# A change to a kernel

A Trainium2 kernel in raw Bass. Each change is traced through the code before it is run; then its result is given, and at the end why.

## The inputs

From the reference program:

~~~python
D_MODEL = 1024
BATCH = 1
SEQ = 512
DEPTH = 1
HEAD_DIM = 64
RET_HEADS = 8
DSA_HEADS = 8
RET_WIDTH = RET_HEADS * HEAD_DIM
DSA_WIDTH = DSA_HEADS * HEAD_DIM
MIX_WIDTH = RET_WIDTH + DSA_WIDTH
IDX_HEADS = 8
IDX_DIM = 64
TOPK_MAX = 256
RET_CHUNK = 128
Q_BLOCK = 128
D_FF = 2816
CONV_WIDTH = 3
ROPE_THETA = 10000.0
EPS = 1e-6
IN_SIZES = (RET_WIDTH, RET_WIDTH, RET_WIDTH, RET_WIDTH,
            DSA_WIDTH, HEAD_DIM, HEAD_DIM,
            IDX_HEADS * IDX_DIM, IDX_DIM, IDX_HEADS)
IN_WIDTH = 4 * RET_WIDTH + DSA_WIDTH + 2 * HEAD_DIM + IDX_HEADS * IDX_DIM + IDX_DIM + IDX_HEADS
DEPTH_2 = 2
N_A_LAYERS = DEPTH_2 // 2
N_B_LAYERS = DEPTH_2 - N_A_LAYERS
HGRN_EXPAND = 128
HGRN_HEADS = D_MODEL // HGRN_EXPAND
HGRN_DK = HGRN_EXPAND
HGRN_DV = D_MODEL // HGRN_HEADS
HGRN_D_KEY = HGRN_HEADS * HGRN_DK
HGRN_D_VAL = HGRN_HEADS * HGRN_DV
HGRN_CHUNK = 64
NSA_HEADS = 16
NSA_KV_HEADS = 4
NSA_GROUP = NSA_HEADS // NSA_KV_HEADS
N_BRANCH = 3
CMP_BLOCK = 32
def setup_inputs(seed=0):
    out = dict(first_inputs(seed))
    for name, value in second_inputs(seed + 1).items():
        if name != "x":
            out[name + "_2"] = value
    return out
def setup_inputs(seed=0):
    import zlib
    import numpy as np
    out = dict(_drawn_inputs(seed))
    spreads = {}
    factors = {'mix_norm_post': 3.308,
     'ffn_norm_pre': 3.174,
     'ffn_norm_post': 4.669,
     'conv_b': 6.691,
     'ada_b_2': 3.399,
     'norm_mix_2': 8.0,
     'norm_ffn_2': 8.0,
     'hgrn_out_norm_2': 8.0,
     'kv_ada_b_2': 8.0,
     'kv_norm_2': 27.059,
     'nsa_k_norm_2': 25.988,
     'cmp_pos_2': 30.129,
     'nsa_q_norm_2': 27.963}
    for name, (base, spread) in spreads.items():
        noise = np.random.default_rng([zlib.crc32(name.encode()), seed]).standard_normal(out[name].shape)
        drawn = base * np.exp(spread * noise) if base else spread * noise
        out[name] = __import__('jax').numpy.asarray(drawn.astype(out[name].dtype))
    for name, factor in factors.items():
        out[name] = (out[name] * factor).astype(out[name].dtype)
    return out
~~~

## The kernel

This version passes the check below. Parts that the changes do not touch are left out, as marked.

~~~python
from contextlib import ExitStack
import numpy as np
import concourse.bass as bass
from concourse import mybir
F32 = mybir.dt.float32
F32R = mybir.dt.float32r
I8 = mybir.dt.int8
ALU = mybir.AluOpType
ACT = mybir.ActivationFunctionType
AX = mybir.AxisListType.X
P = 128
S = 512
# ... lines 13 to 15 left out
HD = 64
# ... lines 17 to 23 left out
SCALE = HD ** -0.5
# ... lines 25 to 64 left out
def build(nc, io, out):
    ctx = ExitStack()
    with ctx:
# ... lines 68 to 109 left out
        ident = small[:, 0:128]
# ... lines 111 to 124 left out
        names = """ident_in consts_in x_in0 x_in1 x_in2 x_in3 vec_rows_in rows_in out_norm_in cmp_pos_in row_in out_done c_act_done ones_done norm_rms xn_ready
            mod_ready rope_done rope_mul kk_roped ret_tab_in ret_carried ret_scaled decayed rel_used picked ret_square ret_rms mixed_ready p_ready
            pv_done y_rms y_sq act_step dve_step hid_gate hid_done sg_done f_abs f_done logf_done k_done
# ... lines 128 to 132 left out
        bank_use, bank_fills, bank_frees, turn = {}, [0] * 8, [0] * 8, [0]
        def plan_bank(key, bank=None, counted=True):
            if bank is None:
                bank = turn[0]
                turn[0] = (bank + 1) % 8
            assert key not in bank_use, key
            bank_use[key] = (bank, bank_fills[bank], bank_frees[bank])
            bank_fills[bank] += counted
            bank_frees[bank] += 1
        FULL, FREE = bank_full, bank_free
        def open_bank(key):
            b, _, free = bank_use[key]
            if free > 0:
                nc.tensor.wait_ge(FREE[b], free)
            return ps[:, b]
        def filled(eng, key):
            b, fill, _ = bank_use[key]
            eng.wait_ge(FULL[b], fill + 1)
            return ps[:, b]
        def full(key):
            return FULL[bank_use[key][0]]
        def free(key):
            return FREE[bank_use[key][0]]
        def evacuated(eng, key):
            b, _, f = bank_use[key]
            eng.wait_ge(FREE[b], f + 1)
# ... lines 159 to 168 left out
        def unit(key, pieces, release, release_first=None):
# ... lines 170 to 174 left out
        def arrived(eng, key, halves=(0, 1)):
            slot, counts = unit_at[key]
            for h in halves:
                eng.wait_ge(landed[2 * slot + h], counts[h])
            return ring[:, slot]
        def in_halves(sl, rows, width):
            return sl.rearrange("p (h x) -> p h x", h=2)[:, :, 0:rows * width].rearrange("p h (k n) -> p h k n", k=rows)
        def columns(w, c0, n, at=0, width=None):
            width = width or n
            def half(h):
                return (lambda sl: in_halves(sl, 4, width)[:, h, :, at:at + n],
# ... lines 186 to 196 left out
        plan_bank("vec")
        def plan_norm(i):
            for kt in range(KT):
                plan_bank(("xT", i, kt))
        def plan_tok_gemm(name, pieces_of, n_units):
            for u in range(n_units):
                for t in range(NT):
                    plan_bank((name, u, t))
# ... lines 205 to 221 left out
        def plan_piece(key, last_bank=None):
# ... lines 223 to 235 left out
        def plan_ffn(i, w_up, w_down):
            for u in range(FFN_UNITS):
                for j in range(4):
                    plan_bank(("up", i, u, j))
# ... lines 240 to 245 left out
                for m, j in ada_after.get((i, u - 1), []):
                    plan_bank(("ada", m, j))
            for m, j in ada_after.get((i, FFN_UNITS - 1), []):
                plan_bank(("ada", m, j))
            for j in range(8):
                plan_bank(("down", i, j))
# ... lines 252 to 257 left out
                unit(("down", i, g), halves, ("sem", "lo_done", splits[0]), ("sem", "lo_done", splits[0] - n))
                for mj in ada_down.get(i, [])[g:g + 1]:
                    ada_unit(*mj)
            if i in ada_down:
                plan_bank(("ada_columns", i))
        def plan_out(name, w, n_in=KT):
            for kt in range(n_in):
                plan_bank((name, "T", kt))
            plan_gemm(name, w)
        def plan_gemm(name, w):
            for u in range(2):
                for t in range(NT):
                    plan_bank((name, u, t))
# ... lines 271 to 289 stand in the diff
            loads, at = [], 0
            total = sum(n for _, n in P1[name])
            for c0, n in P1[name]:
                loads.append(columns(w_in, c0, n, at, total))
                at += n
            for t in range(NT):
                plan_bank((name, t), 4 * (k % 2) + ((t + 1) % NT if k == 0 else t))
            if k == 0:
                plan_bank("vec2", 7)
            if k and P1_ORDER[k - 1] in ROPED:
                for t in range(NT):
                    plan_bank((P1_ORDER[k - 1], "T", t), 4 * ((k - 1) % 2) + ((t + 1) % NT if k == 1 else t))
            if k == INDEX_UNIT:
                for t in range(1, NT):
                    for h in range(RH):
                        plan_bank(("index", t, h), h % 4)
# ... lines 306 to 310 left out
        for t in range(NT - 1):
            plan_bank(("ret_kv", t), 5 + t)
        for h in range(RH):
            plan_bank(("ret_s", h), h % 4)
        for t in range(NT):
            plan_bank(("ret_o", t), 4 + t)
# ... lines 317 to 329 left out
        for key in H_UNITS:
            name, u = key
            for j in range(4):
                plan_bank((name, u, j), j + (4 if name in ("hf", "hq") and u else 0))
# ... lines 334 to 337 left out
        for lv in range(-1, LEVELS):
            for g in range(PAIRS):
                plan_bank(("lev", lv, g), 4 + 2 * (g % 2))
        for i in range(HH + 3):
            if i < HH:
                for b in range(2):
                    plan_bank(("far", i, b), 2 * (i % 2) + b)
            if 1 <= i <= HH:
                plan_bank(("ho", i - 1), 4 + i % 2)
            if i >= 3:
                plan_bank(("mix2", "T", i - 3), 6 + i % 2)
# ... lines 349 to 357 left out
        for key in N_UNITS:
            name, u = key
            for j in range(4):
                plan_bank((name, u, j))
# ... lines 362 to 374 left out
        for t in range(NT):
            plan_bank(("kT", t))
        for step in PREP:
            if step[0] == "q":
                plan_bank(("nT", step[1], 0))
                plan_bank(("nT", step[1], 1))
            else:
                plan_bank(step if len(step) > 1 else step[0])
# ... lines 383 to 387 left out
        for i in range(len(GROUPS) + 2):
            if i < len(GROUPS):
                plan_bank(("cS", i), i % 4)
            if 1 <= i <= len(GROUPS):
                plan_bank(("cT", i - 1), 4 + i % 2)
            if i >= 2:
                plan_bank(("cO", i - 2), 6 + i % 2)
# ... lines 395 to 485 left out
        vec_at, at = {}, 0
# ... lines 487 to 489 left out
        CONV = 64
# ... lines 491 to 513 left out
        def dsa_unit(i):
# ... lines 515 to 517 left out
            return dict(q=T1["aq"][r, h // 2, t * P:(t + 1) * P], k=T1["kk"][r, 0, 0:n], n=n,
                        bias=strip[:, 3 * P:] if t == 0 else sel_bias[t - 1],
                        v=lambda b: av_tok[:, b], slot=h)
        def nsa_unit(i):
# ... lines 522 to 525 left out
            return dict(q=qr_t[r, kp * 4 + g, t * P:(t + 1) * P], k=k_t[r, 2 * br + kp, 0:n], n=n,
                        bias=strip[:, 3 * P - t * P:],
# ... lines 528 to 530 left out
        neg_max = stat[:, 160:168]
        den = fac[:, 0:16].rearrange("p (j h) -> p j h", j=2)
# ... lines 533 to 599 left out
        def _(pool):
# ... lines 601 to 610 left out
            for i, (name, t) in enumerate([(name, t) for name in ROPED if name != "kk" for t in range(NT)]):
# ... lines 612 to 620 left out
                g.tensor_tensor(o, rope_a[:, n % 2], rope_b[:, n % 2], ALU.add).then_inc(s["rope_done"], 1)
# ... lines 622 to 656 left out
            for i in range(len(NSA_GROUPS)):
# ... lines 658 to 662 left out
                g.tensor_tensor(w, w, n_tmp[:, i % 2], ALU.add).then_inc(s["nsa_added"], 1)
        @block.scalar
        def _(act):
# ... lines 666 to 678 left out
            def x_rms(i, t):
# ... lines 680 to 683 left out
                a.activation(stat[:, 4 + t:5 + t], stat[:, t:t + 1], ACT.Sqrt, scale=1.0 / D, bias=eps[:, :]).then_inc(s["norm_rms"], 1)
# ... lines 685 to 742 left out
            def norm_out(i):
                if i in MIXER_NORM:
# ... lines 745 to 747 left out
                    for kt in range(KT):
# ... lines 749 to 751 left out
                        a.activation(ada_acc[:, kt % 2], p, ACT.Identity, scale=gain[:, kt:kt + 1],
                                     bias=0.0 if shift is None else shift[:, kt:kt + 1]).then_inc(free(("xT", i, kt)), 1)
                    return
                if i in FFN_NORM:
# ... lines 756 to 758 left out
                    for kt in range(KT):
# ... lines 760 to 762 left out
                        a.activation(ftmp[:, kt % 4], p, ACT.Identity, scale=gain[:, kt:kt + 1],
                                     bias=0.0 if shift is None else shift[:, kt:kt + 1]).then_inc(free(("xT", i, kt)), 1)
# ... lines 765 to 767 left out
                for kt in range(KT):
# ... lines 769 to 771 left out
                    a.activation(ada_acc[:, kt % 2], p, ACT.Identity, scale=kv_gain[:, kt:kt + 1], bias=kv_shift[:, kt:kt + 1])\
                        .then_inc(s["kv_staged"], 1)
                    a.activation(q_stage[:, kt], p, ACT.Identity, scale=q_gain[:, kt:kt + 1], bias=q_shift[:, kt:kt + 1])\
                        .then_inc(free(("xT", i, kt)), 1)
            def high(key, src, to=w_hi):
                if key in highs:
                    return
                highs.add(key)
# ... lines 780 to 783 left out
                a.activation(to[:, n % depth, 0:src.shape[-1]], src, ACT.Copy).then_inc(s["hi_done"], 1)
            def out_parts(n, name):
                for kind, i in OUT_STEPS:
                    if kind == "x":
                        p = filled(act, (name, "T", i))
                        a.activation(x_hi[:, i], p, ACT.Copy).then_inc(s["out_hi"], 1)
                    else:
                        if (n, i) == (0, 0):
                            filled(act, ("dsa", "B", NT - 1))
# ... lines 793 to 799 left out
            def up_first(i, u):
                for q in range(4):
                    buf = ftmp[:, 4 * (u % 2) + q]
                    if i == 0:
# ... lines 804 to 809 left out
                        a.activation(buf, p, ACT.Identity, scale=vec[:, CONV + 88 + n:CONV + 89 + n],
                                     bias=vec[:, CONV + 132 + n:CONV + 133 + n]).then_inc(s["conv_pre"], 1)
                    elif q < 2:
# ... lines 813 to 821 left out
            def ffn(i):
# ... lines 823 to 834 left out
                for k in range(2):
                    hid_ready(act, i, 2 * FFN_UNITS - 3)
                    a.activation(hid_parts(k)[0], hid[:, k], ACT.Copy).then_inc(s["hid_hi"], 1)
# ... lines 838 to 842 left out
                for g, (k0, n) in enumerate(down_groups):
                    w = arrived(act, ("down", i, g), (0,))
                    for k in range(k0, k0 + n):
                        if k == k0 + n // 2:
                            arrived(act, ("down", i, g), (1,))
                        high(("down", i, k), in_halves(w, n // 2, PIECE)[:, (k - k0) // (n // 2), (k - k0) % (n // 2)])
                        if k < 2:
                            continue
                        hid_ready(act, i, k)
                        if k == 2:
                            filled(act, ("up", i, FFN_UNITS - 1, 3))
                        if k >= 6:
                            piece_read(act, split_at[("down", i, k - 4)])
# ... lines 856 to 891 stand in the diff
            a.activation(c_act[:, :], vcol("c_2"), ACT.Silu).then_inc(s["c_act_done"], 1)
            def p1_out(k, t):
                name = P1_ORDER[k]
                if name == "rg":
                    p = filled(act, (name, t))
                    a.activation(rg_tok[:, t], p, ACT.Silu).then_inc(free((name, t)), 1)
                    return
                p = filled(act, (name, "T", t))
                if name == "kk":
                    a.activation(T1["kk"][:, :, t * P:(t + 1) * P], p[:, 0:2 * P].rearrange("p (k n) -> p k n", k=2), ACT.Copy)\
                        .then_inc(free((name, "T", t)), 1)
                    return
                a.activation(T1[name][:, :, t * P:(t + 1) * P], p.rearrange("p (k n) -> p k n", k=4), ACT.Copy)\
                    .then_inc(free((name, "T", t)), 1)
# ... lines 906 to 922 left out
            for h in range(RH):
                p = filled(act, ("ret_s", h))
                a.activation(ret_sT[h], p, ACT.Copy).then_inc(free(("ret_s", h)), 1)
            def ret_root(i):
                if 1 <= i <= NT:
                    t = i - 1
                    p = filled(act, ("ret_o", t))
                    a.activation(mixed[:, t, 0:512], p, ACT.Copy).then_inc(s["ret_square"], 1)
                    a.activation(ret_sq[:, t], p, ACT.Square).then_inc(free(("ret_o", t)), 1)
                if i == RH + 7:
                    act.wait_ge(s["ret_rms"], 1)
                    a.activation(stat[:, 64:96], stat[:, 32:64], ACT.Sqrt, scale=1.0 / HD, bias=eps[:, :]).then_inc(s["ret_square"], 1)
# ... lines 935 to 942 left out
            def h_result(key, k):
                name, u = key
                if name != "hf":
                    if k < 4:
# ... lines 947 to 949 left out
                        a.activation(dst, p, ACT.Copy if name == "hi" else ACT.Silu).then_inc(free((name, u, k)), 1)
# ... lines 951 to 958 left out
                elif k == 2:
                    after()
                    step(a.activation(fe, fa, ACT.Exp, scale=-1.0))
                elif k == 3:
                    after()
                    a.activation(fa, fe, ACT.Ln, bias=1.0).then_inc(s["f_abs"], 1)
                elif k == 7:
                    for j in range(4):
                        evacuated(act, ("hf", u, j))
                    a.activation(HK[:, 4 * u:4 * u + 4], HK[:, 4 * u:4 * u + 4], ACT.Exp).then_inc(s["k_done"], 1)
                    a.activation(HG[:, 4 * u:4 * u + 4], HG[:, 4 * u:4 * u + 4], ACT.Exp).then_inc(s["f_done"], 1)
# ... lines 970 to 986 left out
            def ho_squares(h):
                p = filled(act, ("ho", h))
                act.wait_ge(s["ho_gated"], h + 1)
                for t in range(NT):
                    step(a.activation(ada_acc[:, 0, t * P:(t + 1) * P], p[:, t * P:(t + 1) * P], ACT.Square,
                                      accum_out=stat[:, 96 + 4 * h + t:97 + 4 * h + t]))
                after()
                a.activation(stat[:, 128 + 4 * h:132 + 4 * h], stat[:, 96 + 4 * h:100 + 4 * h], ACT.Sqrt, scale=1.0 / P, bias=eps[:, :])\
                    .then_inc(s["ho_rms"], 1)
            for i in range(HH + 3):
                if i < HH:
# ... lines 998 to 1000 left out
                    a.activation(far[:, i % 4, 256:768], p, ACT.Copy).then_inc(free(("far", i, 1)), 1)
# ... lines 1002 to 1005 left out
                if i >= 3:
                    p = filled(act, ("mix2", "T", i - 3))
                    a.activation(x_hi[:, i - 3], p, ACT.Copy).then_inc(s["out_hi"], 1)
# ... lines 1009 to 1017 left out
            def n_result(key, k):
# ... lines 1019 to 1022 left out
                if name == "kvs":
                    a.activation(v_nsa[:, k, u], p[:, 256:512], ACT.Copy).then_inc(s["kvraw"], 1)
                    a.activation(raw[:, k, 16 + 4 * u:20 + 4 * u], p[:, 0:256].rearrange("p (h d) -> p h d", h=4), ACT.Copy)\
# ... lines 1026 to 1028 left out
                ins = a.activation(raw[:, k, 6 * u:6 * u + n], p[:, 0:n * HD].rearrange("p (h d) -> p h d", h=n), ACT.Copy)
                if u == 2:
                    ins = a.activation(gates_e[:, k], p[:, 256:304], ACT.Exp, scale=-1.0)
                ins.then_inc(free((name, u, k)), 1)
            def raw_root(done, heads):
                act.wait_ge(s["raw_done"], done)
                sums, roots = [stat[:, at:at + 96].rearrange("p (t h) -> p t h", t=NT)[:, :, heads] for at in (32, 128)]
                a.activation(roots, sums, ACT.Sqrt, scale=1.0 / HD, bias=eps[:, :]).then_inc(s["raw_rms"], 1)
# ... lines 1037 to 1049 left out
            for t in range(NT):
                p = filled(act, ("kT", t))
                a.activation(k_t[:, :, t * P:(t + 1) * P], p.rearrange("p (k n) -> p k n", k=4), ACT.Copy).then_inc(free(("kT", t)), 1)
# ... lines 1053 to 1069 left out
            for i in range(len(GROUPS) + 1):
                if i < len(GROUPS):
# ... lines 1072 to 1074 left out
                    a.activation(cp[:, i % 2, :, 0:NCMP], cl[:, i % 2], ACT.Exp, scale=SCALE).then_inc(s["cmp_p"], 1)
# ... lines 1076 to 1092 left out
        def _(dve):
# ... lines 1094 to 1182 left out
            def gated_added(stage, half, t):
                evacuated(dve, part_key(stage, half, t))
                f = slice(half * HALF, (half + 1) * HALF)
                v.tensor_tensor(x_tok[:, t, f], x_tok[:, t, f], STAGE_Y[stage][:, t, f], ALU.add).then_inc(s["x_ready_v"], 1)
# ... lines 1187 to 1219 left out
            def out_low(n, name, i):
                dve.wait_ge(s["out_hi"], KT * n + i + 1)
                p = filled(dve, (name, "T", i))
                v.tensor_tensor(x_lo[:, i], p, x_hi[:, i].bitcast(F32), ALU.subtract).then_inc(free((name, "T", i)), 1)
# ... lines 1224 to 1229 left out
            def ada_term(m, j, k):
# ... lines 1231 to 1245 left out
                elif k < KT - 1:
# ... lines 1247 to 1249 left out
            def ada_out(m, j):
                p = filled(dve, ("ada", m, j))
                if j >= 4:
                    dve.wait_ge(s[f"gate_row_in{m % 2}"], 16 * (m // 2 + 1))
                    r = row[:, m % 2, (j - 4) * HALF:(j - 3) * HALF]
                    v.tensor_tensor(r, p, r, ALU.add).then_inc(free(("ada", m, j)), 1)
# ... lines 1256 to 1268 left out
            def ada_column(m, j, p, done):
                dst = mod[:, m, 1, 4 * j:4 * j + 4] if j < 2 else mod[:, m, 0, 4 * (j - 2):4 * (j - 1)]
                ins = v.tensor_tensor(dst, p, vec[:, BIAS + 24 * m + 4 * j:BIAS + 24 * m + 4 * j + 4], ALU.add)
# ... lines 1272 to 1275 left out
            def ada_gain(m, j):
                if j >= 2:
                    raw_col = mod[:, m, 0, 4 * (j - 2):4 * (j - 1)]
                    ins = v.scalar_tensor_tensor(mod[:, m, 0, 4 * (j - 2):4 * (j - 1)], raw_col, 1.0,
                                                 MOD_GAIN[m][:, 4 * (j - 2):4 * (j - 1)], ALU.add, ALU.mult)
# ... lines 1281 to 1284 left out
            def low(key, src, to=w_lo, hi=w_hi):
                if key in lows:
                    return
                lows.add(key)
                n = split_at[key]
                dve.wait_ge(s["hi_done"], n + 1)
                width, depth = src.shape[-1], to.shape[1]
                v.tensor_tensor(to[:, n % depth, 0:width], src, hi[:, n % depth, 0:width].bitcast(F32), ALU.subtract).then_inc(s["lo_done"], 1)
# ... lines 1293 to 1295 left out
            def up_taps(i, u, tiles):
                for q in tiles:
                    if i:
                        continue
# ... lines 1300 to 1303 left out
                    step(v.scalar_tensor_tensor(buf[:, 1:S], p[:, 0:S - 1], vec[:, CONV + 44 + n:CONV + 45 + n],
                                                buf[:, 1:S], ALU.mult, ALU.add))
                    after()
                    v.scalar_tensor_tensor(buf[:, 2:S], p[:, 0:S - 2], vec[:, CONV + n:CONV + 1 + n],
                                           buf[:, 2:S], ALU.mult, ALU.add).then_inc(free(("up", i, u, q)), 1)
# ... lines 1309 to 1375 left out
                else:
                    ins.then_inc(free(read), 1)
                    evacuated(dve, read)
                after()
            def raw_squares(t, h0, n):
                w = raw[:, t, h0:h0 + n, :]
                sq = junk[:, 0:n * HD].rearrange("p (h d) -> p h d", h=n)
                step(v.tensor_tensor(sq, w, w, ALU.mult))
                after()
                v.tensor_reduce(stat[:, 32 + 24 * t + h0:32 + n + 24 * t + h0], sq, AX, ALU.add).then_inc(s["raw_done"], 1)
                raw_sums[0] += 1
                dve.wait_ge(s["raw_done"], raw_sums[0])
# ... lines 1388 to 1416 stand in the diff
            norm(0)
            def roped(k, t):
                name = P1_ORDER[k]
                n = NT * ROPED.index(name) + t
                p = filled(dve, (name, t))
                if n >= 2:
                    filled(dve, (ROPED[(n - 2) // NT], "T", (n - 2) % NT))
                a, b, o = rope_a[:, n % 2], rope_b[:, n % 2], rope_o[:, n % 2]
                if name == "kk":
                    step(v.tensor_copy(av_tok[:, t], p[:, 64:128]))
                    step(v.tensor_scalar(iw[:, t], p[:, 192:200], (RH * HD) ** -0.5, None, ALU.mult))
                    for j, c in enumerate((0, 128)):
# ... lines 1429 to 1431 left out
                    v.tensor_tensor(o[:, 0:256].rearrange("p (j q d) -> p j q d", j=2, q=2), bcast(av, [P, 2, 2, HD]),
                                    bcast(bv, [P, 2, 2, HD]), ALU.add).then_inc(s["kk_roped"], 1)
                else:
                    rope(p, t, a, b, 8, (name, t), elsewhere=True)
            def index_sum(t):
                n = (t + 1) * P
                w = isc[t - 1]
                for h in range(RH):
                    i = RH * (t - 1) + h
                    evacuated(dve, ("index", t, h))
                    if h:
                        dve.wait_ge(s["rel_used"], i)
                        v.scalar_tensor_tensor(w, rel[:, i % 2, 0:n], iw[:, t, h:h + 1], w, ALU.mult, ALU.add).then_inc(s["rel_used"], 1)
# ... lines 1445 to 1447 left out
                step(v.tensor_tensor(w[:, t * P:n], w[:, t * P:n], strip[:, 3 * P:], ALU.add))
# ... lines 1449 to 1490 left out
            def ret_states():
                for t in range(NT - 1):
# ... lines 1493 to 1497 left out
                    else:
                        v.tensor_tensor(R, p, ret_R[:, t - 1], ALU.add).then_inc(free(("ret_kv", t)), 1)
# ... lines 1500 to 1517 left out
            def dsa_bias(i):
# ... lines 1519 to 1527 left out
                if 0 <= t < NT:
                    evacuated(dve, ("ret_o", t))
                    step(v.tensor_reduce(sums[:, t], ret_sq[:, t].rearrange("p (h d) -> p h d", h=RH), AX, ALU.add))
# ... lines 1531 to 1544 left out
            def dsa_finish(g, base):
                dve.wait_ge(s["p_ready"], base + 8 * (g + 1))
                step(v.reciprocal(rden[:, g % 2], den[:, g % 2]))
                p = filled(dve, ("dsa", "B", g))
                after()
                v.tensor_tensor(mixed[:, g, 512:1024].rearrange("p (h d) -> p h d", h=RH), p.rearrange("p (h d) -> p h d", h=RH),
                                bcast(rden[:, g % 2].unsqueeze(2), [P, RH, HD]), ALU.mult).then_inc(free(("dsa", "B", g)), 1)
# ... lines 1552 to 1569 left out
            def lev_group(lv, g):
# ... lines 1571 to 1576 left out
                pair = slice(2 * g, 2 * g + 2)
                filled(dve, ("lev", lv, g))
                p = ps[:, 4 + 2 * (g % 2):6 + 2 * (g % 2)]
                if lv < 0:
                    v.tensor_tensor(HQ[:, pair], HQ[:, pair], HG[:, pair], ALU.mult).then_inc(s["q_scaled"], 1)
                    v.tensor_tensor(diag[:, pair].rearrange("p h (s n) -> p (h s) n", s=NT), p.rearrange("p h (s n) -> p (h s) n", s=NT),
                                    bcast(ident.unsqueeze(1), [P, 2 * NT, P]), ALU.mult).then_inc(free(("lev", lv, g)), 1)
# ... lines 1584 to 1682 left out
            def k_chunk(t):
# ... lines 1684 to 1692 left out
                v.tensor_tensor(ko[:, t], b, ko[:, t], ALU.add).then_inc(s["rope2_done"], 1)
# ... lines 1694 to 1702 left out
            def q_chunk(i, next_norm=True):
# ... lines 1704 to 1711 left out
                v.tensor_tensor(n_o[:, i % 2], n_b[:, i % 2], n_o[:, i % 2], ALU.add).then_inc(s["rope2_done"], 1)
# ... lines 1713 to 1733 left out
            def cmp_sums():
# ... lines 1735 to 1746 left out
                v.tensor_reduce(stat[0:NCMP, 244:248], kc_tok, AX, ALU.add).then_inc(s["cmp_sq"], 1)
# ... lines 1748 to 1773 left out
            for i in range(len(GROUPS) + 2):
                if i < len(GROUPS):
                    t, kp = GROUPS[i]
                    L = cl[:, i % 2]
# ... lines 1778 to 1780 left out
                    v.tensor_tensor(L.rearrange("p (q g) c -> p g q c", q=2), p.rearrange("p (g q c) -> p g q c", g=4, q=2)[:, :, :, 0:NCMP],
                                    bcast(cmp_bias[:, t].unsqueeze(1).unsqueeze(1), [P, 4, 2, NCMP]), ALU.add).then_inc(free(("cS", i)), 1)
# ... lines 1783 to 1785 left out
                    v.tensor_tensor(L, L, bcast(fac[:, 32:40].unsqueeze(2), [P, 8, NCMP]), ALU.subtract).then_inc(s["cmp_l"], 1)
# ... lines 1787 to 1806 left out
            def nsa_finish(g, base):
                t, kp, br = NSA_GROUPS[g]
                dve.wait_ge(s["p_ready"], base + 8 * (g + 1))
                step(v.reciprocal(rden[:, g % 2], den[:, g % 2]))
                after()
                step(v.tensor_tensor(rden[:, g % 2], rden[:, g % 2], gates[:, t, 16 + 16 * br + 8 * kp:24 + 16 * br + 8 * kp], ALU.mult))
                p = filled(dve, ("nsa", "B", g))
# ... lines 1814 to 1816 left out
                v.tensor_tensor(n_tmp[:, g % 2].rearrange("p (q g d) -> p g q d", q=2, g=4), p.rearrange("p (g q d) -> p g q d", g=4, q=2),
                                bcast(rden[:, g % 2].rearrange("p (q g) -> p g q", q=2).unsqueeze(3), [P, 4, 2, HD]),
                                ALU.mult).then_inc(free(("nsa", "B", g)), 1)
# ... lines 1820 to 1826 left out
        def _(pe):
            mm = nc.tensor.matmul
            tr = nc.tensor.transpose
            pe.wait_ge(s["ident_in"], 16)
            pe.wait_ge(s["vec_rows_in"], 16 * len(VEC_ROWS))
            b = open_bank("vec")
            tr(b[:, 0:64], vec_rows, ident[0:64, 0:64]).then_inc(full("vec"), 1)
            def other_rows():
                pe.wait_ge(s["rows_in"], ROWS_IN)
                b = open_bank("vec2")
                tr(b[:, 64:152], conv_rows[0], ident[0:88, 0:88])
                tr(b[:, 152:240], conv_rows[1], ident[0:88, 0:88])
                tr(b[:, 240:272], pos_rows[:, 0:128], ident[0:32, 0:32])
                tr(b[:, 272:304], pos_rows[:, 128:256], ident[0:32, 0:32])
                tr(b[:, 304:416], bias_rows, ident[0:112, 0:112]).then_inc(full("vec2"), 1)
            def turn(src, key):
                b = open_bank(key)
                for t in range(NT):
                    ins = tr(b[:, t * P:(t + 1) * P], src(t), ident)
                ins.then_inc(full(key), 1)
            def norm(i):
                banks = [open_bank(("xT", i, kt)) for kt in range(4)]
                for t in range(NT):
                    pe.wait_ge(s["xn_ready"], NT * i + t + 1)
                    for kt in range(4):
                        ins = tr(banks[kt][:, t * P:(t + 1) * P], XN[i][:, t, kt * P:(kt + 1) * P], ident)
                        if t == NT - 1:
                            ins.then_inc(full(("xT", i, kt)), 1)
                for kt in range(4, KT):
                    turn(lambda t: XN[i][:, t, kt * P:(kt + 1) * P], ("xT", i, kt))
            def split_piece(key, qs, bank_keys, bs, n, xl=x_lo, wh=w_hi, wl=w_lo, order=None, beside=None):
                for q, t in order or [(qs, t) for t in range(NT)]:
# ... lines 1859 to 1863 left out
                    if q == 0:
                        bs[t] = open_bank(bank_keys[t])
                    for k in range(2):
# ... lines 1867 to 1870 left out
                        if k == 1 and q == 3:
                            ins.then_inc(full(bank_keys[t]), 1)
                        elif k == 1 and t == NT - 1:
# ... lines 1874 to 1876 left out
            def ada_row(m, j):
                pe.wait_ge(s["acc_done"], ADA_N[(m, j)] + 1)
                pe.wait_ge(s["ones_done"], 1)
                b = open_bank(("ada", m, j))
                if j < 4:
                    ada_sums(m, j, b).then_inc(full(("ada", m, j)), 1)
                else:
                    mm(b, ones[:, :], ada_held(m, j), start=True, stop=True).then_inc(full(("ada", m, j)), 1)
# ... lines 1885 to 1888 left out
            def ffn(i):
                for u in range(FFN_UNITS):
                    keys = [("up", i, u, j) for j in range(4)]
                    bs = [None] * 4
                    for q in range(4):
# ... lines 1894 to 1898 left out
                        for j in range(4):
                            if q == 0:
                                bs[j] = open_bank(keys[j])
# ... lines 1902 to 1907 left out
                            if q == 3 and j < 3:
                                ins.then_inc(full(keys[j]), 1)
                        if q < 3:
                            ins.then_inc(s["piece_done"], 1)
                    ins.then_inc(full(keys[3]), 1)
# ... lines 1913 to 1920 left out
                for k, t, half in steps:
# ... lines 1922 to 1928 left out
                    if k == 0:
                        bs[2 * t + half] = open_bank(("down", i, 2 * t + half))
                    b = bs[2 * t + half]
                    mm(b, hh[:, c], w_hi[:, n % 2, f], start=(k == 0), stop=False)
                    mm(b, hh[:, c], w_lo[:, n % 2, f], start=False, stop=False)
                    ins = mm(b, hl[:, c], w_hi[:, n % 2, f], start=False, stop=(k == FT - 1))
                    if k == FT - 1:
                        ins.then_inc(full(("down", i, 2 * t + half)), 1)
                    elif (t, half) == (NT - 1, 1):
                        ins.then_inc(s["piece_done"], 1)
                if i in ada_down:
                    b = open_bank(("ada_columns", i))
                    for n, mj in enumerate(ada_down[i]):
                        pe.wait_ge(s["acc_done"], ADA_N[mj] + 1)
                        ins = ada_sums(*mj, b, 4 * n)
# ... lines 1944 to 1957 stand in the diff
                            n = u["n"]
                            key = t_key(name, i, n)
                            second = copied_together(n) and i % 2
                            b = ps[:, bank_use[key][0]] if second else open_bank(key)
                            at = n if second else 0
                            for c in range(0, n, P):
# ... lines 1964 to 1971 stand in the diff
                            evacuated(pe, t_key(name, i + q, pair[q]["n"]))
                        slot = (i % 8) // 2
                        nb = pair[0]["n"] // P
                        for c in range(nb):
                            for q in range(2):
                                ins = mm(b[rows_of(q), slot * P:(slot + 1) * P], pair[q]["v"](c), PT[:, (i + q) % 4, c * P:(c + 1) * P],
# ... lines 1978 to 1992 stand in the diff
                    turn(lambda t: src[:, t, kt * P:(kt + 1) * P], (name, "T", kt))
                piece_gemm(name)
            def gemm_piece(name, u, q, bs):
                if u == 0:
                    for kt in (2 * q, 2 * q + 1):
                        evacuated(pe, (name, "T", kt))
                split_piece((name, u), q, [(name, u, t) for t in range(NT)], bs, 512)
            def piece_gemm(name, done=0, bs=None):
                for u in range(2):
                    if u or not done:
                        bs = [None] * NT
                    for q in range(0 if u else done, 2 if u else 4):
# ... lines 2005 to 2008 left out
            def index_scores(t, i):
                if i % 2 == 0:
                    return
                if (t, i) == (1, 1):
                    for nm in ("iq", "kk"):
                        for tt in range(NT):
                            evacuated(pe, (nm, "T", tt))
                banks = [open_bank(("index", t, h)) for h in (i - 1, i)]
                for h, b in zip((i - 1, i), banks):
                    r = rows_of(h % 2)
                    mm(b[:, 0:(t + 1) * P], T1["iq"][r, h // 2, t * P:(t + 1) * P], T1["kk"][r, 1, 0:(t + 1) * P],
                       start=True, stop=True).then_inc(full(("index", t, h)), 1)
            for k, q in P1_PIECES:
# ... lines 2022 to 2030 left out
                if k and P1_ORDER[k - 1] in ROPED:
# ... lines 2032 to 2037 left out
                    b = open_bank((before, "T", q))
                    turned = rk_tok[:, q] if before == "rk" else rope_o[:, i % 2]
                    nb = 2 if before == "kk" else 4
                    for c in range(nb):
                        ins = tr(b[:, c * P:(c + 1) * P], turned[:, c * P:(c + 1) * P], ident)
                    ins.then_inc(full((before, "T", q)), 1)
            for tt in range(NT):
                evacuated(pe, ("rv", tt))
            for t in range(NT - 1):
                b = open_bank(("ret_kv", t))
# ... lines 2048 to 2050 left out
                ins.then_inc(full(("ret_kv", t)), 1)
            for nm in ("rk", "rq", "aq"):
                for tt in range(NT):
                    evacuated(pe, (nm, "T", tt))
            for g in range(RH // 2):
                banks = [open_bank(("ret_s", 2 * g + q)) for q in range(2)]
                for m in range(NT):
                    c = slice(m * P, (m + 1) * P)
                    for q in range(2):
                        ins = mm(banks[q][:, c], T1["rk"][rows_of(q), g, c], T1["rq"][rows_of(q), g, c], start=True, stop=True)
                        if m == NT - 1:
                            ins.then_inc(full(("ret_s", 2 * g + q)), 1)
            evacuated(pe, ("ret_kv", 0))
            pe.wait_ge(s["ret_carried"], 2)
            obs = [open_bank(("ret_o", t)) for t in range(NT)]
            for h in range(RH):
                f = slice(h * HD, (h + 1) * HD)
                pe.wait_ge(s["decayed"], h + 1)
                for t in range(NT):
# ... lines 2070 to 2072 left out
                    if h == RH - 1:
                        ins.then_inc(full(("ret_o", t)), 1)
            def turn_ret():
                pe.wait_ge(s["mixed_ready"], NT)
                for kt in range(4):
                    turn(lambda t: mixed[:, t, kt * P:(kt + 1) * P], ("mix1", "T", kt))
            attention("dsa", turn_ret)
            def wait_mix1():
                for g in range(NT):
                    evacuated(pe, ("dsa", "B", g))
# ... lines 2083 to 2086 left out
            def lev_products(lv, g):
# ... lines 2088 to 2096 left out
                open_bank(("lev", lv, g))
                if lv >= 5:
# ... lines 2099 to 2104 left out
                    ins.then_inc(full(("lev", lv, g)), 1)
# ... lines 2106 to 2110 left out
                ins.then_inc(full(("lev", lv, g)), 1)
            for key, k in H_PIECES:
# ... lines 2113 to 2119 left out
                for j in range(4):
                    if k == 0:
                        bs[j] = open_bank((name, u, j))
# ... lines 2123 to 2129 left out
                    if k == KT - 1:
                        ins.then_inc(full((name, u, j)), 1)
# ... lines 2132 to 2141 left out
            for i in range(HH + 3):
                if i < HH:
# ... lines 2144 to 2149 left out
                    mm(b[:, P:2 * P], K[:, 2], Q[:, 3], start=True, stop=True).then_inc(full(("far", h, 0)), 1)
# ... lines 2151 to 2154 left out
                    mm(b[:, 3 * P:4 * P], K[:, 1], q8[:, h], start=True, stop=True).then_inc(full(("far", h, 1)), 1)
                if 1 <= i <= HH:
# ... lines 2157 to 2167 left out
                    ins.then_inc(full(("ho", h)), 1)
# ... lines 2169 to 2181 left out
            for key, k in N_PIECES:
# ... lines 2183 to 2191 left out
                for j in range(4):
# ... lines 2193 to 2201 left out
                    if k == KT - 1:
                        ins.then_inc(full((name, u, j)), 1)
# ... lines 2204 to 2208 left out
            for t in range(NT):
# ... lines 2210 to 2213 left out
                ins.then_inc(full(("kT", t)), 1)
            def cmp_first(kv, n):
# ... lines 2216 to 2220 left out
                ins.then_inc(full(("cmp1", kv, n)), 1)
            def cmp_second():
# ... lines 2223 to 2232 left out
                ins.then_inc(full("cmp2"), 1)
            def cmp_turn():
# ... lines 2235 to 2238 left out
                ins.then_inc(full("cmpT"), 1)
            def q_turn(i):
                for n, src in enumerate((n_a, n_o)):
# ... lines 2242 to 2248 left out
                    ins.then_inc(full(("nT", i, n)), 1)
# ... lines 2250 to 2264 left out
            for i in range(len(GROUPS) + 2):
                if i < len(GROUPS):
# ... lines 2267 to 2271 left out
                    ins.then_inc(full(("cS", i)), 1)
                if 1 <= i <= len(GROUPS):
# ... lines 2274 to 2278 left out
                    ins.then_inc(full(("cT", i - 1)), 1)
                if i >= 2:
# ... lines 2281 to 2286 left out
                    ins.then_inc(full(("cO", i - 2)), 1)
# ... lines 2288 to 2312 left out
~~~

## The check

Each version is built for the chip and then run in the instruction-level simulator with its race detector on. The run must end, and the outputs must be finite and agree with the reference within bounds. A version can fail by a data race, a semaphore race, a deadlock, NaN or inf, wrong values, a read of memory that it has not written, or a refusal by the build. The simulator fills memory that was never written with NaN and refuses most reads of bytes that still belong to an earlier tile.

## Change 1, to the kernel above

~~~diff
--- before.py
+++ after.py
@@ -271,19 +271,27 @@
                 plan_split_unit((name, u), columns(w, u * 512, 512), (name, u, NT - 1))
         def copied_together(n):
             return n <= 2 * P
+        def by_act(i, n):
+            return i % 2 == 0 and (n > 2 * P or n == 2 * P and i % 4 == 0)
         def t_key(name, i, n):
             return (name, "T", i - i % 2 if copied_together(n) else i)
         def plan_attention(name, n_units, width):
-            for i in range(n_units):
-                plan_bank((name, "S", i), i % 2)
-                if copied_together(width(i)):
-                    if i % 2 == 0:
-                        plan_bank((name, "T", i), 2 + i // 2 % 2)
-                else:
-                    plan_bank((name, "T", i), 2 + i % 2)
-            for g in range(n_units // 8):
-                plan_bank((name, "O", g), 4 + g % 2, counted=False)
-                plan_bank((name, "B", g), 6 + g % 2)
+            at = [0]
+            def in_turn(key):
+                plan_bank(key, 4 + at[0] % 3)
+                at[0] += 1
+            for j in range(n_units // 4 + 2):
+                for i in range(4 * j, min(4 * j + 4, n_units)):
+                    plan_bank((name, "S", i), i % 4)
+                for i in range(4 * j - 4, min(4 * j, n_units)):
+                    if i >= 0 and (i % 2 == 0 or not copied_together(width(i))):
+                        in_turn((name, "T", i))
+                if j == n_units // 4 + 1:
+                    plan_bank((name, "B", (j - 3) // 2), (turn[0] + 4) % 8)
+                elif j >= 3 and j % 2:
+                    in_turn((name, "B", (j - 3) // 2))
+                if j % 2 and j < n_units // 4:
+                    plan_bank((name, "O", j // 2), 7, counted=False)
         plan_norm(0)
         P1_PIECES = [(k, q) for k in range(len(P1_ORDER)) for q in range(4)]
         for k, name in enumerate(P1_ORDER):
@@ -856,36 +864,46 @@
                         a.activation(hid_parts(k)[0], hid[:, k], ACT.Copy).then_inc(s["hid_hi"], 1)
             def attention(name, between):
                 unit_of, n_units, (L, PB, PT, OT), base = ATT[name]
-                for i in range(n_units + 8):
-                    if i < n_units:
-                        if between:
-                            between(i)
-                        u = unit_of(i)
-                        evacuated(act, (name, "S", i))
-                        if i >= 4:
-                            filled(act, t_key(name, i - 4, unit_of(i - 4)["n"]))
-                        if i % 8 == 0 and i >= 16:
-                            evacuated(act, (name, "B", i // 8 - 2))
-                        a.activation(PB[:, i % 4, 0:u["n"]], L[:, i % 4, 0:u["n"]], ACT.Exp, scale=-1.0,
-                                     bias=neg_max[:, i % 8:i % 8 + 1],
-                                     accum_out=den[:, (i // 8) % 2, u["slot"]:u["slot"] + 1]).then_inc(s["p_ready"], 1)
-                    j = i - 4
-                    if i % 2 == 1 and 0 <= j - 1 < n_units and not copied_together(unit_of(j - 1)["n"]):
-                        pt_out(name, j - 1)
-                    if i >= 13 and i % 8 == 5:
-                        g = (i - 13) // 8
+                def exponent(i):
+                    if i >= n_units:
+                        return
+                    if between:
+                        between(i)
+                    u = unit_of(i)
+                    evacuated(act, (name, "S", i))
+                    if i >= 4:
+                        filled(act, t_key(name, i - 4, unit_of(i - 4)["n"]))
+                    if i % 8 == 0 and i >= 16:
+                        evacuated(act, (name, "B", i // 8 - 2))
+                    a.activation(PB[:, i % 4, 0:u["n"]], L[:, i % 4, 0:u["n"]], ACT.Exp, scale=-1.0,
+                                 bias=neg_max[:, i % 8:i % 8 + 1],
+                                 accum_out=den[:, (i // 8) % 2, u["slot"]:u["slot"] + 1]).then_inc(s["p_ready"], 1)
+                for j in range(n_units // 4 + 1):
+                    pt_out(name, 4 * j - 4, n_units)
+                    exponent(4 * j)
+                    pt_out(name, 4 * j - 2, n_units)
+                    for i in range(4 * j + 1, 4 * j + 4):
+                        exponent(i)
+                    if j and j % 2 == 0:
+                        g = j // 2 - 1
                         act.wait_ge(s["pv_done"], base + 8 * (g + 1))
                         if g >= 2:
                             filled(act, (name, "B", g - 2))
                         p = ps[:, bank_use[name, "O", g][0]]
                         a.activation(OT[:, g % 2], p, ACT.Copy).then_inc(free((name, "O", g)), 1)
-            def pt_out(name, i):
+            def pt_out(name, i, n_units):
                 unit_of, _, (_, _, PT, _), base = ATT[name]
+                if i < 0 or not (by_act(i, unit_of(i)["n"])):
+                    return
                 n = unit_of(i)["n"]
                 if i >= 4:
-                    act.wait_ge(s["pv_done"], base + i - 3)
+                    act.wait_ge(s["pv_done"], base + i - (2 if copied_together(n) else 3))
                 p = filled(act, (name, "T", i))
-                a.activation(PT[:, i % 4, 0:n], p[:, 0:n], ACT.Copy).then_inc(free((name, "T", i)), 1)
+                if copied_together(n):
+                    a.activation(PT[:, i % 4:i % 4 + 2, 0:n], p[:, 0:2 * n].rearrange("p (q n) -> p q n", q=2), ACT.Copy)\
+                        .then_inc(free((name, "T", i)), 1)
+                else:
+                    a.activation(PT[:, i % 4, 0:n], p[:, 0:n], ACT.Copy).then_inc(free((name, "T", i)), 1)
             act.wait_ge(s["e_done"], 1)
             sqrt_table()
             norm(0)
@@ -1388,29 +1406,38 @@
             raw_sums = [0]
             def attention(name, bias_ready, finish):
                 unit_of, n_units, (L, PB, PT, _), base = ATT[name]
-                for i in range(n_units + 8):
-                    if i < n_units:
-                        u = unit_of(i)
-                        bias_ready(i)
-                        p = filled(dve, (name, "S", i))
-                        if i >= 4:
-                            dve.wait_ge(s["p_ready"], base + i - 3)
-                        v.tensor_tensor_reduce(L[:, i % 4, 0:u["n"]], p[:, 0:u["n"]], u["bias"], -SCALE, 3e38,
-                                               ALU.add, ALU.min, neg_max[:, i % 8:i % 8 + 1]).then_inc(free((name, "S", i)), 1)
-                    j = i - 4
-                    if 0 <= j < n_units and i % 2 == 1:
-                        n = unit_of(j)["n"]
-                        if j >= 4:
-                            dve.wait_ge(s["pv_done"], base + j - 3)
-                        key = t_key(name, j, n)
-                        pt = filled(dve, key)
-                        if copied_together(n):
-                            v.tensor_copy(PT[:, (j - 1) % 4:j % 4 + 1, 0:n], pt[:, 0:2 * n].rearrange("p (q n) -> p q n", q=2))\
-                                .then_inc(free(key), 1)
-                        else:
-                            v.tensor_copy(PT[:, j % 4, 0:n], pt[:, 0:n]).then_inc(free(key), 1)
-                    if i >= 15 and i % 8 == 7:
-                        finish((i - 15) // 8, base)
+                def logits(i):
+                    if i >= n_units:
+                        return
+                    u = unit_of(i)
+                    bias_ready(i)
+                    p = filled(dve, (name, "S", i))
+                    if i >= 4:
+                        dve.wait_ge(s["p_ready"], base + i - 3)
+                    v.tensor_tensor_reduce(L[:, i % 4, 0:u["n"]], p[:, 0:u["n"]], u["bias"], -SCALE, 3e38,
+                                           ALU.add, ALU.min, neg_max[:, i % 8:i % 8 + 1]).then_inc(free((name, "S", i)), 1)
+                def turned(i):
+                    n = unit_of(i)["n"]
+                    if by_act(i - 1 if copied_together(n) else i, n):
+                        return
+                    if i >= 4:
+                        dve.wait_ge(s["pv_done"], base + i - 3)
+                    key = t_key(name, i, n)
+                    pt = filled(dve, key)
+                    if copied_together(n):
+                        v.tensor_copy(PT[:, (i - 1) % 4:i % 4 + 1, 0:n], pt[:, 0:2 * n].rearrange("p (q n) -> p q n", q=2))\
+                            .then_inc(free(key), 1)
+                    else:
+                        v.tensor_copy(PT[:, i % 4, 0:n], pt[:, 0:n]).then_inc(free(key), 1)
+                for j in range(n_units // 4 + 2):
+                    for i in range(4 * j, 4 * j + 3):
+                        logits(i)
+                    if 1 <= j <= n_units // 4:
+                        turned(4 * j - 3)
+                        turned(4 * j - 1)
+                    logits(4 * j + 3)
+                    if j >= 3 and j % 2:
+                        finish((j - 3) // 2, base)
             v.memset(eps[:, :], EPS).then_inc(s["e_done"], 1)
             p = filled(dve, "vec")
             v.tensor_copy(vec[:, 0:CONV], p[:, 0:CONV]).then_inc(free("vec"), 1)
@@ -1944,14 +1971,14 @@
                     ins.then_inc(full(("ada_columns", i)), 1)
             def attention(name, turn_half):
                 unit_of, n_units, (L, PB, PT, OT), base = ATT[name]
-                for j in range(n_units // 2 + 4):
-                    if 2 * j < n_units:
-                        pair = [unit_of(2 * j + q) for q in range(2)]
-                        banks = [open_bank((name, "S", 2 * j + q)) for q in range(2)]
+                for j in range(n_units // 4 + 2):
+                    for i in range(4 * j, min(4 * j + 4, n_units), 2):
+                        pair = [unit_of(i + q) for q in range(2)]
+                        banks = [open_bank((name, "S", i + q)) for q in range(2)]
                         for q in range(2):
                             mm(banks[q][:, 0:pair[q]["n"]], pair[q]["q"], pair[q]["k"], start=True, stop=True)\
-                                .then_inc(full((name, "S", 2 * j + q)), 1)
-                    for i in (2 * j - 4, 2 * j - 3):
+                                .then_inc(full((name, "S", i + q)), 1)
+                    for i in range(4 * j - 4, 4 * j):
                         if 0 <= i < n_units:
                             u = unit_of(i)
                             pe.wait_ge(s["p_ready"], base + i + 1)
@@ -1964,8 +1991,18 @@
                                 ins = tr(b[:, at + c:at + c + P], PB[:, i % 4, c:c + P], ident)
                             if second or not copied_together(n):
                                 ins.then_inc(full(key), 1)
-                    i = 2 * j - 6
-                    if 0 <= i < n_units:
+                    if j >= 3 and j % 2:
+                        g = (j - 3) // 2
+                        if g == n_units // 8 - 1:
+                            turn_half()
+                        b = open_bank((name, "B", g))
+                        evacuated(pe, (name, "O", g))
+                        for c in range(4):
+                            ins = tr(b[:, c * P:(c + 1) * P], OT[:, g % 2, c * P:(c + 1) * P], ident)
+                        ins.then_inc(full((name, "B", g)), 1)
+                    for i in (4 * j - 4, 4 * j - 2):
+                        if not 0 <= i < n_units:
+                            continue
                         pair = [unit_of(i + q) for q in range(2)]
                         b = open_bank((name, "O", i // 8)) if i % 8 == 0 else ps[:, bank_use[name, "O", i // 8][0]]
                         for q in range(2):
@@ -1978,15 +2015,6 @@
                                          start=(c == 0), stop=(c == nb - 1))
                                 if c == nb - 1:
                                     ins.then_inc(s["pv_done"], 1)
-                    if j >= 7 and j % 4 == 3:
-                        g = (j - 7) // 4
-                        if g == n_units // 8 - 1:
-                            turn_half()
-                        b = open_bank((name, "B", g))
-                        evacuated(pe, (name, "O", g))
-                        for c in range(4):
-                            ins = tr(b[:, c * P:(c + 1) * P], OT[:, g % 2, c * P:(c + 1) * P], ident)
-                        ins.then_inc(full((name, "B", g)), 1)
             def out_gemm(name, src, wait):
                 wait()
                 for kt in range(4, KT):
~~~

### Trace

1. The hunks, in order.
 - Planning: adds `by_act`. S keys go to banks `i % 4`, T keys and most B keys share a ring `4 + at[0] % 3`, O is always bank 7, and the last B is in `(turn[0] + 4) % 8`.
 - Scalar queue: the loop goes in fours. `pt_out` filters by `by_act` and can copy a pair into `PT[:, i % 4:i % 4 + 2]`.
 - Vector queue: `logits` and `turned`, in fours.
 - Tensor queue, first part: four S and four T per trip.
 - Tensor queue, second part: B moves before PV, and PV takes two pairs per trip.
 - Tensor queue, third part: the old B block is removed.

2. Does the plan order equal the Tensor order on each bank? Counts in `bank_use` depend on it. Each plan trip j gives S(4j..4j+3), T(4j-4..4j-1), then B, then O. The Tensor loop does S, T, `if j >= 3 and j % 2` B, then PV, whose `open_bank((name, "O", i // 8)) if i % 8 == 0` fires at 4j-4 = 8g, so j = 2g+1. The plan gives O(j // 2) for odd j < n_units // 4. With the 32 dsa units (four t of eight heads): O0..O3 at j = 1, 3, 5, 7, and B0..B3 at j = 3, 5, 7, 9. Both sides agree.

3. The ring for dsa (n = 128, 256, 384, 512).
 - j=1: T0 b4, T2 b5. j=2: T4 b6, T6 b4. j=3: T8 b5, T10 b6, B0 b4. j=4: T12 b5, T14 b6.
 - j=5: T16 b4, T17 b5, T18 b6, T19 b4, B1 b5.
 - j=6: T20 b6, T21 b4, T22 b5, T23 b6.
 - j=7: T24 b4, T25 b5, T26 b6, T27 b4, B2 b5. j=8: T28 b6, T29 b4, T30 b5, T31 b6.

4. Four T keys in three banks: can T19 wait for ever on T16? T16 is even with n=384, so Scalar frees it in `pt_out(name, 4 * j - 4, n_units)`, the first call of its trip 5. That needs T16 filled and `pv_done >= base + 13`, which PV of trip 4 gives. It waits neither for T19 nor for an exponent of trip 5. Then `pt_out(18)` needs T18, and exponents 21 to 23 need T17..T19 filled, all reachable.
 B1 in b5 waits for T17, freed by Vector `turned(17)`. Before it come logits 20 to 22, which wait for p_ready 17 to 19, all from Scalar's trip 4. T22 waits for B1, freed by `finish(1)` at the end of Vector trip 5, after `logits(23)`. That needs p_ready 20 and S23, which the Tensor queue issued before T16. No cycle.

5. Is every T copied exactly once?
 - n=128: `by_act` is false, so Vector `turned(4j-3)` and `turned(4j-1)` copy both pairs.
 - n=256: the pair at 4j-4 goes to Scalar; `turned(4j-3)` evaluates `by_act(4j-4)` and returns. The pair at 4j-2 goes to Vector.
 - n>256: evens go to Scalar, odds to Vector.
 The last calls are `pt_out(28)`, `pt_out(30)` in Scalar trip 8, and `turned(29)`, `turned(31)` in Vector trip 8. Nothing is left out. `pt_out(-4)` and `pt_out(-2)` return on `i < 0` before `unit_of`.

6. Reuse of PT slots. A Scalar pair copy at i=8 overwrites slots 0 and 1, units 4 and 5, so it needs six products done; `base + i - 2` = base+6. A single i=16 overwrites unit 12: `i - 3` = 13 products. A Vector pair with odd i=11 overwrites units 6 and 7, needing eight; `i - 3` = 8. `pv_done` counts on the last matmul of each unit, and the Trainium skill states that matmuls complete in program order. The counts are exact.

7. PB, L, neg_max and den. `exponent(i)` waits for T(i-4) filled before writing `PB[:, i % 4]`; a pair's fill is signalled only by its second transpose. `logits(i)` waits for `base + i - 3`, so exponent i-4 has read its L slot, and neg_max with period 8 is covered too. den at i=16 waits for `evacuated(act, (name, "B", 0))`, which `finish(0)` gives in Vector trip 3, before `logits(16)`.

8. O now has one bank instead of two. O1 opens in trip 3 and waits for O0's free. Scalar copies O0 at the end of its trip 2, after `pv_done >= base + 8`, which Tensor trip 2 supplies. B0 in Tensor trip 3 already waits on the same copy. Scalar's trip 2 needs S and T only up to Tensor trip 2. OT slot reuse at g=2 waits for B0 filled, from trip 3. O3 is copied at Scalar j=8, the last trip, and B3 follows at Tensor j=9. This chain loses overlap but ends.

9. Banks left by ret_o: 4..7. O0 in bank 7 waits for ret_o 3, freed in `ret_root(4)`, called by `between(4)` at the head of `exponent(4)`, before any wait there; `pt_out(0)` has n=128 and returns. T0 in b4 waits for ret_o 0, freed in exponent 1. T4 in b6 waits for ret_o 2, freed in exponent 3. `dsa_bias` also waits on ret_o frees; its index lines are left out, but its order by i on the Vector queue is unchanged. The wait for `ret_rms` in exponent 15 comes after exponents 12 to 14, none of which needs it.

10. Last B against `turn_half`. The half turn opens mix1 T 0..3 in `turn[0]` onward if the next planned keys are those, as `plan_out` draws them; B takes the fifth bank, and kt=4 takes that bank after B on both plan and queue. No order conflict follows, though `turn_half` for nsa is left out. If one of these is bank 7, the open waits for O3, which Scalar frees without needing B3.

11. Bank semaphores fed by two engines. b4 is freed by Scalar for T16 and by Vector for T19. T19's fill waits for T16's free, so the increments are ordered, and PV's later wait on T16 is already met. O keeps `counted=False`, and indeed no matmul raises FULL for it.

12. PSUM hazards. T banks are touched by one copier per key, then reopened through FREE. PV writes bank 7 while S sits in 0..3. O slots are filled one pair after another, so a slot's `start` does not cut an open sum in another slot; the two q's sit on separate rows. The pair copy reads `p[:, 0:2 * n]`, at most 512 fp32, one bank, legal for Scalar.

13. nsa: units come in groups of eight that share `t, kp, br`, so a batch of four has one width, and steps 4 to 8 hold for any mix of widths provided the group count gives `n_units` divisible by eight. `nsa_finish` keeps its place: after logits 8g+15 and turned 8g+11, as before.

14. Weighing: no fault was found. The riskiest new access is T19 into the bank of T16, closed by `pt_out(name, 4 * j - 4, n_units)` standing first in the Scalar trip and by the FREE wait in `open_bank`. The residual risk lies in left-out lines such as the nsa half turn. The forecast is a pass.

Verdict before the run: it passes the check (chance of passing: 85 in 100).

### Result

The version passed the check. It also gave the right result on a Trainium2 chip.

## Why change 1 passed

A near version deadlocked:

~~~text
DeadlockException: Deadlock detected!
simulate(): machine quiescent with 13 timeline(s) still parked — deadlock:
  Core 0: PE waits for ACT, ACT waits for PE.
  Core 0: PE is stuck at I-10235 (Matmult, kernel.py:1870): bank_free4 (Sem112) is 17 and must be >= 18. ACT I-1298 (Activation, kernel.py:769) would add 1, but comes 57 instructions after I-1198, where ACT is stuck; 103 more instructions would add to it.
  Core 0: ACT is stuck at I-1198 (EventSemaphore, just before kernel.py:790): bank_full4 (Sem104) is 17 and must be >= 18. PE I-10238 (Matmult, kernel.py:1870) would add 1, but comes 3 instructions after I-10235, where PE is stuck; 103 more instructions would add to it.
[cut]
~~~

From that version to this one:

~~~diff
--- before.py
+++ after.py
@@ -287,5 +287,7 @@
                     if i >= 0 and (i % 2 == 0 or not copied_together(width(i))):
                         in_turn((name, "T", i))
-                if j >= 3 and j % 2:
+                if j == n_units // 4 + 1:
+                    plan_bank((name, "B", (j - 3) // 2), (turn[0] + 4) % 8)
+                elif j >= 3 and j % 2:
                     in_turn((name, "B", (j - 3) // 2))
                 if j % 2 and j < n_units // 4:
~~~

The riskiest place is the last B. The plan draws `("dsa", "B", 3)` before the mix1 transposes, but the Tensor queue issues `turn_half()` first and only then `b = open_bank((name, "B", g))`. A bank's counts follow plan order, so the two orders must not meet in one bank. `plan_bank((name, "B", (j - 3) // 2), (turn[0] + 4) % 8)` ensures this if the mix1 keys come next in turn: kt 0 to 3 take `turn[0]` to `turn[0] + 3`, B the fifth bank, and kt 4 reuses it after B in both orders.

The near version lacks that branch, so the last B comes from `in_turn`. The ring runs T28 b6, T29 b4, T30 b5, T31 b6, which puts B3 in bank 4. The message fits: PE I-10235, likely the first transpose of one `turn` inside `turn_half()`, needs `bank_free4` 18, a count that includes the release of B3, whose transposes PE has not yet issued. ACT I-1198, likely at `filled(act, ("dsa", "B", NT - 1))`, needs `bank_full4` 18. I-10238, three later, would be that turn's fourth transpose, which carries its increment. Which kt fell on bank 4 is not printed. The rule comes from the code: per bank, planned order must equal issue order.

The trace in hindsight. The forecast was right. Step 10 decided it: "B takes the fifth bank". It left the order of plan and queue at kt 0 to 3 implicit, and it rested on "if the next planned keys are those", since the lines that call `plan_attention` and `plan_out` are left out. Step 14 ranked T19 after T16 as riskiest; the near run broke at the last B instead. Step 3 stopped at T31 b6; one more draw gives bank 4, the bank in the message. Steps 9 and 13 also leaned on left-out lines: what `between` calls, and the grouping of nsa units. The pass settles, for these inputs, the doubt about the half turn and those guesses; the chip result was also right.

To carry over. When a change moves PSUM banks in a kernel that counts fills and frees from a plan, check each bank's planned order against the Tensor queue's issue order, above all where a callback such as `turn_half()` opens banks ahead of a key planned earlier.
